# A change to a kernel

A Trainium2 kernel in Tile for eight cores. Each change is traced through the code before it is run; then its result is given, and at the end why.

## The inputs

From the reference program:

~~~python
D_MODEL = 1024
BATCH = 1
SEQ = 512
DEPTH = 1
D_MIX = D_MODEL
POOL_WIDTH = D_MIX // 4
POOL_WINDOWS = (2, 4, 8, 16)
POOL_GROUP = POOL_WIDTH // len(POOL_WINDOWS)
ATT_WIDTH = D_MIX - POOL_WIDTH
HEAD_DIM = 64
N_ATT_HEADS = ATT_WIDTH // HEAD_DIM
DILATED_GROUPS = ((128, 1), (512, 4), (2048, 16))
ATT_BLOCK = 128
N_BUCKETS = 32
MAX_DISTANCE = 2048
N_EXPERTS = 32
TOP_K = 4
D_FF = D_MODEL
SWIGLU_LIMIT = 7.0
SWIGLU_ALPHA = 1.702
MOE_BLOCK = 128
RMS_EPS = 1e-5
NEG_INF = -1e30
kernel_name = 'hybrid_pool_dilated_attn_moe'
_drawn_inputs = setup_float32
def setup_float32(seed: int = 0) -> dict:
    key = jax.random.key(0)
    ks = jax.random.split(key, 16)
    f32 = jnp.float32
    n_in = POOL_WIDTH + 3 * ATT_WIDTH
    nrm = lambda k, shape, scale: jax.random.normal(k, shape, f32) * scale
    return {
        'x': jax.random.normal(ks[0], (BATCH, SEQ, D_MODEL), f32),
        'norm1_g': 1.0 + nrm(ks[1], (DEPTH, D_MODEL), 0.05),
        'w_in': nrm(ks[2], (DEPTH, D_MODEL, n_in), D_MODEL ** -0.5),
        'pool_w': nrm(ks[3], (DEPTH, len(POOL_WINDOWS), POOL_GROUP, POOL_GROUP), POOL_GROUP ** -0.5),
        'pool_scale': 1.0 + nrm(ks[4], (DEPTH, POOL_WIDTH), 0.1),
        'rel_bias': nrm(ks[5], (N_BUCKETS, N_ATT_HEADS), 0.5),
        'w_out': nrm(ks[6], (DEPTH, D_MIX, D_MODEL), D_MIX ** -0.5),
        'norm2_g': 1.0 + nrm(ks[7], (DEPTH, D_MODEL), 0.05),
        'router_w': nrm(ks[8], (DEPTH, D_MODEL, N_EXPERTS), D_MODEL ** -0.5),
        'router_b': nrm(ks[9], (DEPTH, N_EXPERTS), 0.01),
        'w_gate_up': nrm(ks[10], (DEPTH, N_EXPERTS, D_MODEL, 2 * D_FF), D_MODEL ** -0.5),
        'b_gate_up': nrm(ks[11], (DEPTH, N_EXPERTS, 2 * D_FF), 0.02),
        'w_down': nrm(ks[12], (DEPTH, N_EXPERTS, D_FF, D_MODEL), D_FF ** -0.5),
        'b_down': nrm(ks[13], (DEPTH, N_EXPERTS, D_MODEL), 0.02),
        'final_g': 1.0 + nrm(ks[14], (D_MODEL,), 0.05),
    }
def setup_float32(seed=0):
    import zlib
    import numpy as np
    out = dict(_drawn_inputs(seed))
    spreads = {}
    factors = {'b_gate_up': 5.538, 'b_down': 6.299}
    for name, (base, spread) in spreads.items():
        noise = np.random.default_rng([zlib.crc32(name.encode()), seed]).standard_normal(out[name].shape)
        drawn = base * np.exp(spread * noise) if base else spread * noise
        out[name] = __import__('jax').numpy.asarray(drawn.astype(out[name].dtype))
    for name, factor in factors.items():
        out[name] = (out[name] * factor).astype(out[name].dtype)
    return out
def setup_inputs():
    return {k: jnp.asarray(v).astype(jnp.bfloat16) for k, v in setup_float32(0).items()}
~~~

## The kernel

This version passes the check below. Parts that the changes do not touch are left out, as marked.

~~~python
import math
from contextlib import ExitStack
import ml_dtypes
import numpy as np
import concourse.bass as bass
import concourse.tile as tile
from concourse import mybir
from concourse.kernels.custom_comms.operand import get_peer_info
from concourse.libnrt import ArmIdentity
BF = mybir.dt.bfloat16
F32 = mybir.dt.float32
HF = mybir.dt.float16
ALU = mybir.AluOpType
ACT = mybir.ActivationFunctionType
AX = mybir.AxisListType
G8 = [list(range(8))]
CORES = ("core_a", "core_b", "hbm")
CAP = 64
EPS = 1e-5
NEG = -30000.0
WBUFS = 13
DEPTH = 4
N0, N1 = 18, 22
BUCKET_STARTS = [*range(16), 16, 22, 30, 40, 54, 73, 99, 134, 182, 246, 332, 450]
def input_shard_spec():
    return {
        "w_gate_up": (None, CORES, None, None),
        "b_gate_up": (None, CORES, None),
        "w_down": (None, CORES, None, None),
    }
def _bf(a):
    return np.asarray(a, np.float32).astype(ml_dtypes.bfloat16)
# ... lines 33 to 41 left out
        mult = (delta <= 128) + (delta % 4 == 0) + (delta % 16 == 0)
# ... lines 43 to 64 left out
def _const_bf():
    eye = np.eye(128, dtype=np.float32)
    tri = np.zeros((128, 128), np.float32)
    one = np.zeros((128, 128), np.float32)
    for k in range(64):
        one[k, :] = 1.0
        for m in range(128):
            tri[k, m] = 1.0 if k < m % 64 else 0.0
    iota = np.broadcast_to(np.arange(1, CAP + 1, dtype=np.float32)[None], (128, CAP))
    return _bf(np.concatenate([eye, eye[::-1], tri, one, iota], axis=1))
def kernel(tc, ins, outs):
    with ExitStack() as es:
        _Kernel(tc, ins, outs, es).run()
class _Kernel:
    def __init__(self, tc, ins, outs, es):
        self.tc, self.nc, self.ins, self.out = tc, tc.nc, ins, outs[0]
        self.pool = es.enter_context(tc.sbuf_pool(name="main", bufs=1))
        self.wp = es.enter_context(tc.sbuf_pool(name="wts", bufs=1))
        self.psp = es.enter_context(tc.psum_pool(name="ps", bufs=1))
        self.drp = es.enter_context(tc.tile_pool(name="dr", bufs=1, space=bass.MemoryType.DRAM))
    def T(self, shape, dt, name, **kw):
        return self.pool.tile(shape, dt, name=name, **kw)
    def PS(self, dt=F32, last=False):
        return self.psp.tile([128, 512 if dt == F32 else 1024], dt, tag="pl" if last else "ps", bufs=1 if last else 7, name="ps")
    def run(self):
        with self.tc.manual_schedule(engines={mybir.EngineType.PE, mybir.EngineType.SP, mybir.EngineType.Pool}):
            self.body()
    def exchange(self, dst, src, **pattern):
        tc = self.tc
        with tc.collective(replica_groups=G8, shared_outs=[dst], sems=1) as cc:
            (s0,) = cc.sems
            inc = cc.remote_dma_broadcast_einops(dst, src, remote_sem=s0, **pattern)
            cc.wait_inc(s0, inc, acquire=[dst])
    def stream(self):
        ins = self.ins
        for i in range(16):
            e, j = divmod(i, 4)
            t = self.gu[e, j] = self.wp.tile([128, 8, 2, 256], BF, tag="w", bufs=WBUFS, name="gu")
# ... lines 103 to 106 left out
        for i in range(8):
            q, e2 = divmod(i, 2)
            t = self.wp.tile([128, 2, 8, 256], BF, tag="w", bufs=WBUFS, name="wd")
            for ee in range(2):
# ... lines 111 to 113 left out
                for fh in range(2):
                    yield self.wdma(t[:, ee, 4 * fh:4 * fh + 4, :], src[:, 4 * fh:4 * fh + 4, q * 256:(q + 1) * 256])
    def weights(self, upto, after=None):
        while len(self.wq) < upto and next(self.wgen, None) is not None:
            if after is not None:
                self.dep(self.wq[-1], after.ins, "turn")
                after = None
    def dep(self, later, earlier, reason):
        self.tc.add_manual_dep(later, earlier.name, mybir.DependencyInfo(mybir.DependencyClass.Sync, mybir.DependencyReason.DATA), reason=reason)
    def wdma(self, dst, src):
        d = self.nc.sync.dma_start(out=dst, in_=src)
        if len(self.wq) >= DEPTH:
            self.dep(d.ins, self.wq[-DEPTH], "pace")
        self.wq.append(d.ins)
        return d
    def body(self):
        tc, nc, ins, out = self.tc, self.nc, self.ins, self.out
        T, PS = self.T, self.PS
        PE, DVE, SC, POOL, SP = nc.tensor, nc.vector, nc.scalar, nc.gpsimd, nc.sync
        self.gu, self.wd, self.wq, self.wgen = {}, {}, [], self.stream()
        SLOW = dict(allow_slow_non_contiguous=True)
        cbf_d = nc.inline_tensor(_const_bf(), name="cbf")
        oh_d = nc.inline_tensor(_bias_rows(), name="onehot")
        band_d = nc.inline_tensor(_pool_bands(), name="bands")
        def ids(eng):
            pid = eng.partition_id()
            grp = eng.snap(pid // 2)
            odd = eng.snap(pid % 2)
            return pid, grp, odd, eng.snap(grp * 3 + odd * 2), eng.snap(grp * 3 + 1)
# ... lines 143 to 151 left out
        SC.dma_start(out=cbf[:], in_=cbf_d[:, :])
        rowsb = T([8, 128], BF, "rowsb")
        SC.dma_start(out=rowsb[0:8, :], in_=ins["norm1_g"][0].rearrange("(k p) -> k p", p=128))
# ... lines 155 to 157 left out
        ident, flip, tri, ones = (cbf[:, 128 * n:128 * n + 128] for n in range(4))
        iota = cbf[:, 512:512 + CAP]
# ... lines 160 to 162 left out
        for o, src, n in ((0, hA * 64 + 256, 64), (64, hB * 64 + 256, 64), (128, hA * 64 + 1024, 64), (192, hB * 64 + 1024, 64),
                          (256, hA * 64 + 1792, 64)):
            SP.dma_start(out=wraw[:, :, o:o + n], in_=win[:, :, bass.ds(src, n)])
        ppid, pgrp, podd, pA, pB = ids(POOL)
        POOL.dma_start(out=lw[0:32, 0:1], in_=ins["rel_bias"][:, bass.ds(pA, 1)], **SLOW)
        POOL.dma_start(out=lw[0:32, 1:2], in_=ins["rel_bias"][:, bass.ds(pB, 1)], **SLOW)
        oh = T([34, 640], BF, "oh")
        POOL.dma_start(out=oh[:], in_=oh_d[:, :])
# ... lines 171 to 174 left out
        pfill = PS(last=True)
        def fill(n, cols=512, bank=pfill):
            for _ in range(n):
                PE.matmul(bank[:, :cols], wz[:, 0:128], wz[:, :cols], start=True, stop=True)
# ... lines 179 to 186 left out
        bline = self.drp.tile([2, 640], HF, name="bline")
        line = T([2, 640], HF, "line")
# ... lines 189 to 206 left out
        SP.dma_start(out=bline[:], in_=line[:])
        for o, src, n in ((320, hB * 64 + odd * 32 + 1792, 32), (352, grp * 64, 64)):
# ... lines 209 to 211 left out
        SP.dma_start(out=tab[:], in_=bass.AP(tensor=bline[:].tensor, offset=0, ap=[[1, 128], [640, 2], [1, 512]]))
# ... lines 213 to 221 left out
        POOL.dma_start(out=band[:], in_=band_d[bass.ds(ppid, 1)].rearrange("a p b t -> p (a b) t"))
        plw = T([64, 32], BF, "plw")
        POOL.dma_start(out=plw[:], in_=ins["pool_w"][0][bass.ds(pgrp, 1), :, bass.ds(podd * 32, 32)].rearrange("a p d -> p (a d)"), **SLOW)
        pscb = T([128, 1], BF, "pscb")
        DVE.memset(pscb[:], 1.0)
        POOL.dma_start(out=pscb[96:128, :], in_=ins["pool_scale"][0, bass.ds(ppid * 32, 32)].rearrange("(p a) -> p a", a=1), **SLOW)
# ... lines 228 to 232 left out
        SP.dma_start(out=wos[0:64, :, 0, :], in_=wo2[0])
        SP.dma_start(out=wos[0:64, :, 1, :], in_=wo2[2])
        SP.dma_start(out=wos[64:96, :, 0, :], in_=wo2[1, 0:32])
        SP.dma_start(out=wos[64:96, :, 1, :], in_=wo2[1, 32:64])
        SP.dma_start(out=wo[96:128, :, :], in_=wod[0:256, :].rearrange("(r c) n -> c r n", c=32))
# ... lines 238 to 240 left out
        gfb = T([128, 512], BF, "gfb")
# ... lines 242 to 247 left out
        POOL.dma_start(out=rows2[64:72, :], in_=ins["norm2_g"][0].rearrange("(k p) -> k p", p=128))
        POOL.dma_start(out=rows2[0:64, :], in_=ins["b_gate_up"][0].rearrange("e (f p) -> (e f) p", p=128))
        POOL.dma_start(out=rw[:], in_=ins["router_w"][0].rearrange("(k p) e -> p k e", p=128))
        rb = T([128, 32], BF, "rb")
        POOL.dma_start(out=rb[:], in_=ins["router_b"][0].partition_broadcast(128))
        bdn = T([32, 1024], BF, "bdn")
        POOL.dma_start(out=bdn[:], in_=ins["b_down"][0])
# ... lines 255 to 258 left out
        every = T([128, 8, 512], BF, "every", tag="s2")
        gall = T([128, 8, 4], BF, "gall")
        rall = T([128, 8, 1], F32, "rall")
        block = ExitStack()
# ... lines 263 to 282 left out
        def scores(n):
# ... lines 284 to 295 left out
            DVE.reciprocal(rl[:], ll[:])
            DVE.tensor_scalar(pr[:, :w], pr[:, :w], rl[:], None, op0=ALU.mult)
            st[n] = pr
        def transposes(n):
            i, h = items[n]
            w = 128 * (i + 1)
            pr = st[n]
            pt = PS(HF)
            for j in range(i + 1):
                PE.transpose(pt[:, j * 128:(j + 1) * 128], pr[:, j * 128:(j + 1) * 128], identh[:])
            pts = T([128, 512], HF, "pts", bufs=3)
            (DVE.tensor_copy if h else SC.copy)(pts[:, :w], pt[:, :w])
            st[n] = pts
        def values(n):
            i, h = items[n]
            dv = slice(0, 64) if h == 0 else slice(64, 96)
            for j in range(i + 1):
                PE.matmul(mix[dv, i * 128:(i + 1) * 128], vu[:, j, dv], st[n][:, j * 128:(j + 1) * 128], start=j == 0, stop=j == i)
        mine = T([128, 8, 64], HF, "mine")
        mixv = mix[:].rearrange("p (s t) -> p s t", s=8)
        def evac(i):
            DVE.tensor_scalar(mine[:, 2 * i:2 * i + 2, :], mixv[:, 2 * i:2 * i + 2, :], psc[:], None, op0=ALU.mult)
        def vproj(ih):
            ps = PS()
            for ii in range(2):
                i = 2 * ih + ii
                for k in range(8):
                    PE.matmul(ps[:, ii * 160:ii * 160 + 160], hT[:, k, i * 128:(i + 1) * 128], wraw[:, k, 256:416], start=k == 0, stop=k == 7)
            DVE.tensor_tensor(vu[:, 2 * ih:2 * ih + 2, :], ps[:, 0:320].rearrange("p (a b) -> p a b", a=2),
                              rs[:, 2 * ih:2 * ih + 2].unsqueeze(2).to_broadcast([128, 2, 160]), op=ALU.mult)
        vproj(0)
        for n in range(2):
# ... lines 328 to 332 left out
        for i in range(4):
            PE.matmul(psb[0:64, i * 128:(i + 1) * 128], vu[:, i, 96:160], band[:, 0 if i == 0 else 1, :], start=True, stop=i == 0)
            if i:
                PE.matmul(psb[0:64, i * 128:(i + 1) * 128], vu[:, i - 1, 96:160], band[:, 2, :], start=False, stop=True)
        pooled = T([64, 512], HF, "pooled")
        SC.copy(pooled[:], psb[0:64, :])
        for n in range(8):
            transposes(n)
            fill(2, 256)
            if n + 4 < 8:
                scores(n + 4)
            if n == 1:
                PE.matmul(mix[96:128, :], plw[:], pooled[:], start=True, stop=True, tile_position=(0, 96))
            if n:
                values(n - 1)
# ... lines 348 to 350 left out
        evac(0)
        fill(4)
        send0 = cc.remote_dma_broadcast_einops(rec[:], mine[:], remote_sem=cc.sems[0], rearrange="R P S F -> S P R F")
        cc.wait_inc(cc.sems[0], send0, acquire=[rec[:]])
        self.weights(N1, cc.last_trigger)
        pair = T([128, 2, 64], F32, "pair")
        POOL.tensor_tensor(pair[:, 0, :], identf[:, 0:64], identf[:, 64:128], op=ALU.add)
        POOL.tensor_scalar(pair[:, 0, :], pair[:, 0, :], 1.0 / 1024.0, None, op0=ALU.mult)
        POOL.tensor_copy(pair[:, 1, :], pair[:, 0, :])
        pairv = pair[:].rearrange("p a b -> p (a b)")
        prow = PS(BF)
        PE.transpose(prow[:, 0:72], rows2[:], ident[0:72, 0:72])
        cols = T([128, 72], F32, "cols")
        SC.copy(cols[:], prow[:, 0:72])
        upb = T([128, 4, 8], F32, "upb")
        POOL.tensor_scalar(upb[:], cols[:, 0:64].rearrange("p (e g f) -> p e g f", g=2, f=8)[:, :, 1, :], 1.0, None, op0=ALU.add)
        rwg = T([128, 8, 32], F32, "rwg")
        POOL.tensor_tensor(rwg[:], rw[:], cols[:, 64:72].unsqueeze(2).to_broadcast([128, 8, 32]), op=ALU.mult)
        px = [PS(), PS()]
        for c in range(2):
            for r in range(8):
                for h in range(2):
                    PE.matmul(px[c][64 * h:64 * h + 64, 0:256], rec[:, r, :], wo[:, r, 512 * h + 256 * c:512 * h + 256 * c + 256], start=r == 0, stop=False)
            PE.matmul(px[c][:, 0:256], ident, xo[:, 256 * c:256 * c + 256], start=False, stop=True)
        x2 = T([128, 512], F32, "x2")
        junk2 = T([128, 512], BF, "junk2")
        def rstd_of(cols_, name):
            pp = PS()
            for n_, c_ in enumerate(cols_):
                PE.matmul(pp[:, 0:1], pairv, c_, start=n_ == 0, stop=n_ == len(cols_) - 1)
            s2 = T([128, 1], F32, name + "m")
            DVE.tensor_scalar(s2[:], pp[:, 0:1], EPS, None, op0=ALU.add)
            r_ = T([128, 1], F32, name + "r")
            POOL.tensor_tensor(r_[:], s2[:], mhalf[:], op=ALU.pow)
            return r_
        s1 = T([128, 2], F32, "n2s")
        SC.activation(junk2[:, 0:256], px[0][:, 0:256], ACT.Square, accum_out=s1[:, 0:1])
        DVE.tensor_copy(x2[:, 0:256], px[0][:, 0:256])
        SC.activation(junk2[:, 256:512], px[1][:, 0:256], ACT.Square, accum_out=s1[:, 1:2])
        DVE.tensor_copy(x2[:, 256:512], px[1][:, 0:256])
        pxt = PS()
        for c in range(2):
            PE.transpose(pxt[:, c * 128:(c + 1) * 128], x2[:, c * 128:(c + 1) * 128], identf[:])
        rstd2 = rstd_of([s1[:, 0:1], s1[:, 1:2]], "n2")
        h2 = T([128, 512], BF, "h2")
        DVE.scalar_tensor_tensor(h2[:], x2[:], rstd2[:], g2b[:], op0=ALU.mult, op1=ALU.mult)
        send1 = cc.remote_dma_broadcast_einops(every[:], h2[:], remote_sem=cc.sems[1], repeat="R p f -> S p R f")
        for c in range(2, 4):
            PE.transpose(pxt[:, c * 128:(c + 1) * 128], x2[:, c * 128:(c + 1) * 128], identf[:])
        x2t = T([128, 512], F32, "x2t", tag="hn", bufs=2)
        SC.copy(x2t[:], pxt[:])
        plg = PS()
        for kk in range(8):
            h, c = kk // 4, kk % 4
            for dup in range(2):
                PE.matmul(plg[64 * dup:64 * dup + 64, 0:32], x2t[:, c * 128 + 64 * h:c * 128 + 64 * h + 64], rwg[:, kk, :], start=kk == 0, stop=kk == 7)
        lg = T([128, 32], F32, "lg")
        DVE.scalar_tensor_tensor(lg[:], plg[:, 0:32], rstd2[:], rb[:], op0=ALU.mult, op1=ALU.add)
        v8 = T([128, 8], F32, "v8")
        DVE.max(v8[:], lg[:])
        nv = T([128, 1], F32, "nv")
        DVE.tensor_scalar(nv[:], v8[:, 0:1], -1.0, None, op0=ALU.mult)
        ex = T([128, 32], F32, "ex")
        SC.activation(ex[:], lg[:], ACT.Exp, bias=nv[:])
        em = T([128, 32], F32, "em")
        es_ = T([128, 1], F32, "es_")
        DVE.scalar_tensor_tensor(em[:], lg[:], v8[:, 3:4], ex[:], op0=ALU.is_ge, op1=ALU.mult, accum_out=es_[:])
        er = T([128, 1], F32, "er")
        DVE.reciprocal(er[:], es_[:])
        gates = T([128, 8, 4], BF, "gates")
        DVE.tensor_scalar(gates[:], em[:].rearrange("p (s e) -> p s e", s=8), er[:], None, op0=ALU.mult)
        send2 = cc.remote_dma_broadcast_einops(gall[:], gates[:], remote_sem=cc.sems[2], rearrange="R P S F -> S P R F")
        cc.wait_inc(cc.sems[1], send1, acquire=[every[:]])
        cc.wait_inc(cc.sems[2], send2, acquire=[gall[:]])
        gates_sent = cc.last_trigger
        x2b = T([128, 512], F32, "x2b", tag="junk", bufs=2)
        fill(5)
        pgt = PS(BF)
        PE.transpose(pgt[0:32, 0:128], gates[:].rearrange("p s e -> p (s e)"), ident)
        gtt = T([32, 128], BF, "gtt")
        SC.copy(gtt[:], pgt[0:32, 0:128])
        pbd = PS()
        for h in range(2):
            PE.matmul(pbd[64 * h:64 * h + 64, :], gtt[:, 0:64], bdn[:, 512 * h:512 * h + 512], start=True, stop=True)
        DVE.tensor_tensor(x2b[:], pbd[:], x2[:], op=ALU.add)
        fill(3)
        msk = T([128, 8, 4], BF, "msk")
        DVE.tensor_scalar(msk[:], gall[:], 0.0, None, op0=ALU.is_gt)
        ppos = PS()
        PE.matmul(ppos[:, 0:32], tri[0:64, :], msk[0:64].rearrange("p r e -> p (r e)"), start=True, stop=False)
        for r in range(7):
            PE.matmul(ppos[:, 4 * (r + 1):32], ones[0:64, :], msk[0:64, r:r + 1, :].to_broadcast([64, 7 - r, 4]), start=False, stop=r == 6)
        fill(3)
        posm = T([128, 8, 4], BF, "posm")
        self.weights(4 * WBUFS, gates_sent)
        DVE.scalar_tensor_tensor(posm[:].rearrange("p r e -> p (r e)"), ppos[:, 0:32], 1.0, msk[:].rearrange("p r e -> p (r e)"), op0=ALU.add, op1=ALU.mult)
        def onehot(pos):
            P = T([128, 8, 4, CAP], BF, "P", tag="s4")
            for r, n in ((0, 1), (1, 1), (2, 2), (4, 2), (6, 2)):
                DVE.tensor_tensor(P[:, r:r + n].rearrange("p r e s -> p (r e) s"), iota.unsqueeze(1).to_broadcast([128, 4 * n, CAP]),
                                  pos[:, r:r + n, :].rearrange("p r e -> p (r e)").unsqueeze(2).to_broadcast([128, 4 * n, CAP]), op=ALU.is_equal)
            return P
        def gather(P, eighth):
            XT = T([128, 8, 4 * CAP], BF, "XT", tag="s1")
            for cc2 in range(2):
                pg = {(c, h): PS(last=eighth and cc2 == 1 and c + h == 4) for c in (2 * cc2, 2 * cc2 + 1) for h in range(2)}
                for r in range(8):
                    for c in (2 * cc2, 2 * cc2 + 1):
                        for h in range(2):
                            hs = slice(64 * h, 64 * h + 64)
                            PE.matmul(pg[c, h][:, 0:4 * CAP], every[hs, r, c * 128:(c + 1) * 128], P[hs, r].rearrange("p e s -> p (e s)"), start=r == 0, stop=r == 7)
                for lo, hi in ((0, CAP), (CAP, 4 * CAP)) if cc2 else ((0, 4 * CAP),):
                    for c, h in pg:
                        (SC.copy if h else DVE.tensor_copy)(XT[:, 4 * h + c, lo:hi], pg[c, h][:, lo:hi])
            return XT
        P = onehot(posm)
        XT = gather(P, True)
        posr = T([128, 8, 4], F32, "posr")
        DVE.scalar_tensor_tensor(posr[:].rearrange("p r e -> p (r e)"), ppos[:, 0:32], 1.0, msk[:].rearrange("p r e -> p (r e)"), op0=ALU.add, op1=ALU.mult)
        rounds = T([128, 1], F32, "rounds")
        top = T([128, 1], F32, "top")
        roundi = T([128, 1], mybir.dt.int32, "roundi")
        def count_rounds():
            pc = PS()
            PE.matmul(pc[:, 0:32], ones[0:64, :], msk[0:64].rearrange("p r e -> p (r e)"), start=True, stop=True)
            cnt = T([128, 4], F32, "cnt")
            DVE.tensor_reduce(cnt[:], pc[:, 0:32].rearrange("p (r e) -> p e r", r=8), AX.X, ALU.add)
            DVE.tensor_reduce(top[:], cnt[:], AX.X, ALU.max)
            DVE.tensor_scalar(rounds[:], top[:], float(CAP), None, op0=ALU.is_gt)
            for n in range(2, -(-512 // CAP)):
                DVE.scalar_tensor_tensor(rounds[:], top[:], float(n * CAP), rounds[:], op0=ALU.is_gt, op1=ALU.add)
            send3 = cc.remote_dma_broadcast_einops(rall[:], rounds[:], remote_sem=cc.sems[3], repeat="R p f -> S p R f")
            cc.wait_inc(cc.sems[3], send3, acquire=[rall[:]])
            block.close()
            DVE.tensor_reduce(top[:], rall[:].rearrange("p r f -> p (r f)"), AX.X, ALU.max)
            DVE.tensor_copy(roundi[:], top[:])
        def onehots(ee, P, psl, eighth):
            if ee == 0:
                psl.extend((PS(last=eighth), PS()))
            pts = [PS(BF), PS(BF)]
            for r in range(8):
                hs = slice(64 * (r % 2), 64 * (r % 2) + 64)
                PE.transpose(pts[r % 2][0:CAP, (r // 2) * 64:(r // 2) * 64 + 64], P[hs, r, ee, :], ident[hs, hs])
            for r in range(8):
                hs = slice(64 * (r % 2), 64 * (r % 2) + 64)
                PE.matmul(psl[r % 2][0:CAP, ee:ee + 1], P[hs, r, ee, :], gall[hs, r, ee:ee + 1], start=r < 2, stop=r >= 6)
            gv = gat[0:CAP, ee, :].rearrange("p (a b t) -> p b a t", b=2, t=64)
            for b in range(2):
                (SC.copy if b else DVE.tensor_copy)(gv[:, b], pts[b][0:CAP, 0:256].rearrange("p (a t) -> p a t", a=4))
            if ee == 3:
                DVE.tensor_copy(gsl[0:CAP, :], psl[0][0:CAP, 0:4])
                DVE.tensor_tensor(gsl[0:CAP, :], gsl[0:CAP, :], psl[1][0:CAP, 0:4], op=ALU.add)
        gat = T([128, 4, 512], BF, "gat", tag="s5")
        gsl = T([128, 4], F32, "gsl")
        def gateup(e, XT, slot, after):
            gs = T([128, 8, CAP], BF, "gs", bufs=2)
            us = T([128, 8, CAP], BF, "us", bufs=2)
            for j in range(4):
                fs = slice(2 * j, 2 * j + 2)
                wt = slot(j)
                for g in range(2):
                    pgu = PS()
                    for ff in range(2):
                        for k in range(8):
                            PE.matmul(pgu[:, ff * CAP:(ff + 1) * CAP], wt[:, k, g, ff * 128:(ff + 1) * 128],
                                      XT[:, k, e * CAP:(e + 1) * CAP], start=k == 0, stop=k == 7)
                    pv = pgu[:, 0:2 * CAP].rearrange("p (f s) -> p f s", f=2)
                    if g == 0:
                        DVE.tensor_tensor(gs[:, fs, :], pv, cols[:, e * 16 + 2 * j:e * 16 + 2 * j + 2].unsqueeze(2).to_broadcast([128, 2, CAP]), op=ALU.add)
                    else:
                        for ff in range(2):
                            SC.activation(us[:, 2 * j + ff, :], pv[:, ff, :], ACT.Identity, bias=upb[:, e, 2 * j + ff:2 * j + ff + 1])
                after(j)
            DVE.tensor_scalar(gs[:], gs[:], 7.0, None, op0=ALU.min)
            sg = T([128, 8, CAP], BF, "sg", tag="sgd")
            SC.activation(sg[:], gs[:], ACT.Sigmoid, scale=1.702)
            DVE.tensor_tensor(sg[:], sg[:], gs[:], op=ALU.mult)
            DVE.tensor_scalar(us[:], us[:], 8.0, -6.0, op0=ALU.min, op1=ALU.max)
            a = T([128, 8, CAP], BF, f"act{e}")
            DVE.tensor_tensor(a[:], us[:], sg[:], op=ALU.mult)
            return a
        act = []
        psl = []
        def after(e, j):
            if e == 1:
                onehots(j, P, psl, True)
            if e == 2 and j == 0:
                count_rounds()
            self.weights(4 * WBUFS + 16 * e + 4 * (j + 1))
        for e in range(4):
            act.append(gateup(e, XT, lambda j: self.gu[e, j], lambda j: after(e, j)))
        self.weights(96)
        x3 = T([128, 512], F32, "x3", tag="hn", bufs=2)
        s3 = T([128, 2], F32, "n3s")
        xg = T([128, 512], F32, "xg", tag="hn", bufs=2)
        px3 = None
        rs = T([128, 8, 8, 2, 64], BF, "rs", tag="s3")
        snd = [rs[:, q] for q in range(4)]
        rcv = [rs[:, 4 + q] for q in range(4)]
        sums = {}
        def presum(q):
            sums[q] = T([128, 2, 64], BF, "sm", bufs=2)
            half = T([128, 4, 128], F32, "half", tag="junk", bufs=2)
            rv = rcv[q].rearrange("p r k t -> p r (k t)")
            POOL.tensor_tensor(half[:], rv[:, 0:4, :], rv[:, 4:8, :], op=ALU.add)
            POOL.tensor_tensor(half[:, 0:2, :], half[:, 0:2, :], half[:, 2:4, :], op=ALU.add)
            POOL.tensor_tensor(sums[q][:].rearrange("p k t -> p (k t)"), half[:, 0, :], half[:, 1, :], op=ALU.add)
        def reduce(q):
            h, a = divmod(q, 2)
            hs = slice(64 * h, 64 * h + 64)
            cs = slice(256 * a, 256 * a + 256)
            if q < 3:
                sm = sums[q]
                for kk in range(2):
                    PE.matmul(px3[hs, 256 * a + 128 * kk:256 * a + 128 * kk + 128], sm[:, kk, :], ident, start=True, stop=True)
            else:
                for kk in range(2):
                    for r in range(8):
                        PE.matmul(px3[hs, 256 * a + 128 * kk:256 * a + 128 * kk + 128], rcv[q][:, r, kk, :], ident, start=r == 0, stop=r == 7)
            DVE.tensor_tensor(x3[hs, cs], px3[hs, cs], x2b[hs, cs], op=ALU.add)
            POOL.tensor_tensor(xg[hs, cs], x3[hs, cs], gfb[hs, cs], op=ALU.mult)
            SC.activation(junk2[hs, cs], x3[hs, cs], ACT.Square, accum_out=s3[hs, a:a + 1])
        def down(e, a, wt):
            py = PS()
            for f in range(8):
                PE.matmul(py[0:CAP, 0:256], a[:, f, :], wt[:, f, :], start=f == 0, stop=f == 7)
            yg = T([128, 256], BF, "yg", bufs=3)
            if e % 2:
                DVE.tensor_scalar(yg[0:CAP, :], py[0:CAP, 0:256], gsl[0:CAP, e:e + 1], None, op0=ALU.mult)
            else:
                SC.activation(yg[0:CAP, :], py[0:CAP, 0:256], ACT.Copy, scale=gsl[0:CAP, e:e + 1])
            return yg
        def combine(e, yg, po):
            for kk in range(2):
                PE.matmul(po[kk][:], yg[0:CAP, kk * 128:(kk + 1) * 128], gat[0:CAP, e, :], start=e == 0, stop=e == 3)
        def tokens(bank):
            return bank[:].rearrange("p (s t) -> p s t", s=8)
        def finish(q, e, yg, po):
            combine(e, yg, po)
            if e == 3:
                DVE.tensor_copy(snd[q][:, :, 0, :], tokens(po[0]))
                SC.copy(snd[q][:, :, 1, :], tokens(po[1]))
                self.exchange(rcv[q], snd[q], rearrange="R P S a b -> S P R a b")
        pend = None
        for q in range(4):
            po = [PS(), PS()]
            for e in range(4):
                yg = down(e, act[e], self.wd[q, e])
                if pend:
                    finish(*pend)
                pend = (q, e, yg, po)
                if q and e == 3:
                    presum(q - 1)
                if q == 2 and e == 1:
                    px3 = PS(last=True)
                if q >= 2 and e == 1:
                    reduce(q - 2)
        finish(*pend)
        spare = PS()
        fill(2, bank=spare)
        reduce(2)
        fill(4, bank=spare)
        self.overflow(roundi, posr, onehot, gather, onehots, gateup, down, combine, tokens, snd, rcv, ident, x2b, x3, xg, gfb, s3, junk2)
        reduce(3)
        rstd3 = rstd_of([s3[:, 0:1], s3[:, 1:2]], "n3")
        y = T([128, 512], BF, "y")
        DVE.tensor_scalar(y[:, 0:256], xg[:, 0:256], rstd3[:], None, op0=ALU.mult)
        SC.activation(y[:, 256:512], xg[:, 256:512], ACT.Copy, scale=rstd3[:])
        fin = T([128, 8, 512], BF, "fin", tag="s2")
        oview = out[0].rearrange("(r t) (h c) -> h t r c", r=8, h=2)
        pa_of = {a.logical: a.pa for a in (ArmIdentity(k, n=128) for k in range(128))}
        with tc.collective(replica_groups=G8, shared_outs=[fin[:]], sems=3) as cc:
            for arm in tc.SwitchCoreId([mybir.EngineType.Pool, mybir.EngineType.SP, mybir.EngineType.Activation], n=128):
                rank = arm.logical % 8
                base = arm.logical - rank
                if rank:
                    peer = get_peer_info(arm.pa, pa_of[base])
                    cc.remote_dma(fin[:, rank, :], y[:], remote_sem=cc.sems[(rank - 1) // 3], pid=peer.peer_pid, routing_id=peer.peer_routing_id, dma_engine_mask=peer.peer_dma_mask)
                else:
                    cc.wait_entry_barrier(synchronizes=[fin[:]])
                    for h in range(2):
                        hs = slice(64 * h, 64 * h + 64)
                        (SP if h else SC).dma_start(out=oview[h, :, 0:1], in_=y[hs, :].unsqueeze(1))
                    for n in range(3):
                        ranks = range(3 * n + 1, min(3 * n + 4, 8))
                        total = sum(bin(get_peer_info(pa_of[base + r], arm.pa).peer_dma_mask).count("1") for r in ranks)
                        sl = slice(ranks[0], ranks[-1] + 1)
                        cc.wait_inc(cc.sems[n], total, acquire=[fin[:, sl, :]])
                        for h in range(2):
                            hs = slice(64 * h, 64 * h + 64)
                            (SP if h else SC).dma_start(out=oview[h, :, sl], in_=fin[hs, sl, :])
    def overflow(self, roundi, posr, onehot, gather, onehots, gateup, down, combine, tokens, snd, rcv, ident, x2b, x3, xg, gfb, s3, junk2):
        tc, nc, ins, PS = self.tc, self.nc, self.ins, self.PS
        PE, DVE, SC, POOL, SP = nc.tensor, nc.vector, nc.scalar, nc.gpsimd, nc.sync
        n = nc.values_load(roundi[0:1, 0:1], min_val=0, max_val=-(-512 // CAP) - 1, skip_runtime_bounds_check_because="a count of thresholds passed")
        with tc.If(n > 0):
            for q in range(4):
                POOL.memset(snd[q], 0.0)
            with tc.For_i(0, n):
                DVE.tensor_scalar(posr[:], posr[:], -float(CAP), None, op0=ALU.add)
                P = onehot(posr)
                XT = gather(P, False)
                acts, psl = [], []
                for e in range(4):
                    src = ins["w_gate_up"][0, e].rearrange("(k p) c -> p k c", p=128)
                    def slot(j):
                        t = self.wp.tile([128, 8, 2, 256], BF, tag="w", bufs=WBUFS, name="gu")
                        for g in range(2):
                            SP.dma_start(out=t[:, :, g, :], in_=src[:, :, g * 1024 + 256 * j:g * 1024 + 256 * j + 256])
                        return t
                    acts.append(gateup(e, XT, slot, lambda j: None))
                    onehots(e, P, psl, False)
                for q in range(4):
                    po = [PS(), PS()]
                    for e in range(4):
                        t = self.wp.tile([128, 2, 8, 256], BF, tag="w", bufs=WBUFS, name="wd")
                        SP.dma_start(out=t[:, 0], in_=ins["w_down"][0, e].rearrange("(f p) c -> p f c", p=128)[:, :, q * 256:(q + 1) * 256])
                        combine(e, down(e, acts[e], t[:, 0]), po)
                    for kk in range(2):
                        DVE.tensor_tensor(snd[q][:, :, kk, :], snd[q][:, :, kk, :], tokens(po[kk]), op=ALU.add)
            for q in range(4):
                h, a = divmod(q, 2)
                hs, cs = slice(64 * h, 64 * h + 64), slice(256 * a, 256 * a + 256)
                self.exchange(rcv[0], snd[q], rearrange="R P S a b -> S P R a b")
                px = PS()
                for kk in range(2):
                    for r in range(8):
                        PE.matmul(px[hs, 128 * kk:128 * kk + 128], rcv[0][:, r, kk, :], ident, start=r == 0, stop=r == 7)
                to = x3 if q < 3 else x2b
                DVE.tensor_tensor(to[hs, cs], to[hs, cs], px[hs, 0:256], op=ALU.add)
                if q < 3:
                    POOL.tensor_tensor(xg[hs, cs], x3[hs, cs], gfb[hs, cs], op=ALU.mult)
                    SC.activation(junk2[hs, cs], x3[hs, cs], ACT.Square, accum_out=s3[hs, a:a + 1])
~~~

## The check

Each version is built for the chip and then run in the instruction-level simulator with its race detector on. The run must end, and the outputs must be finite and agree with the reference within bounds. A version can fail by a data race, a semaphore race, a deadlock, NaN or inf, wrong values, a read of memory that it has not written, or a refusal by the build. The simulator fills memory that was never written with NaN and refuses most reads of bytes that still belong to an earlier tile. Tile gives a tile its slot at its first write; tiles of one tag take their slots in the order in which the code first writes them, while other ready work may be reordered; a deadlock over slots is found when the kernel is built.

## Change 1, to the kernel above

~~~diff
--- before.py
+++ after.py
@@ -450,10 +450,10 @@
                 DVE.tensor_tensor(P[:, r:r + n].rearrange("p r e s -> p (r e) s"), iota.unsqueeze(1).to_broadcast([128, 4 * n, CAP]),
                                   pos[:, r:r + n, :].rearrange("p r e -> p (r e)").unsqueeze(2).to_broadcast([128, 4 * n, CAP]), op=ALU.is_equal)
             return P
-        def gather(P, eighth):
+        def gather(P):
             XT = T([128, 8, 4 * CAP], BF, "XT", tag="s1")
             for cc2 in range(2):
-                pg = {(c, h): PS(last=eighth and cc2 == 1 and c + h == 4) for c in (2 * cc2, 2 * cc2 + 1) for h in range(2)}
+                pg = {(c, h): PS(last=cc2 == 1 and c + h == 4) for c in (2 * cc2, 2 * cc2 + 1) for h in range(2)}
                 for r in range(8):
                     for c in (2 * cc2, 2 * cc2 + 1):
                         for h in range(2):
@@ -464,7 +464,7 @@
                         (SC.copy if h else DVE.tensor_copy)(XT[:, 4 * h + c, lo:hi], pg[c, h][:, lo:hi])
             return XT
         P = onehot(posm)
-        XT = gather(P, True)
+        XT = gather(P)
         posr = T([128, 8, 4], F32, "posr")
         DVE.scalar_tensor_tensor(posr[:].rearrange("p r e -> p (r e)"), ppos[:, 0:32], 1.0, msk[:].rearrange("p r e -> p (r e)"), op0=ALU.add, op1=ALU.mult)
         rounds = T([128, 1], F32, "rounds")
@@ -484,25 +484,29 @@
             block.close()
             DVE.tensor_reduce(top[:], rall[:].rearrange("p r f -> p (r f)"), AX.X, ALU.max)
             DVE.tensor_copy(roundi[:], top[:])
-        def onehots(ee, P, psl, eighth):
-            if ee == 0:
-                psl.extend((PS(last=eighth), PS()))
+        def transposed(pv, gv, to, psl, col):
             pts = [PS(BF), PS(BF)]
             for r in range(8):
                 hs = slice(64 * (r % 2), 64 * (r % 2) + 64)
-                PE.transpose(pts[r % 2][0:CAP, (r // 2) * 64:(r // 2) * 64 + 64], P[hs, r, ee, :], ident[hs, hs])
+                PE.transpose(pts[r % 2][0:CAP, (r // 2) * 64:(r // 2) * 64 + 64], pv(hs, r), ident[hs, hs])
             for r in range(8):
                 hs = slice(64 * (r % 2), 64 * (r % 2) + 64)
-                PE.matmul(psl[r % 2][0:CAP, ee:ee + 1], P[hs, r, ee, :], gall[hs, r, ee:ee + 1], start=r < 2, stop=r >= 6)
-            gv = gat[0:CAP, ee, :].rearrange("p (a b t) -> p b a t", b=2, t=64)
+                PE.matmul(psl[r % 2][0:CAP, col:col + 1], pv(hs, r), gv(hs, r), start=r < 2, stop=r >= 6)
+            tv = to.rearrange("p (a b t) -> p b a t", b=2, t=64)
             for b in range(2):
-                (SC.copy if b else DVE.tensor_copy)(gv[:, b], pts[b][0:CAP, 0:256].rearrange("p (a t) -> p a t", a=4))
+                (SC.copy if b else DVE.tensor_copy)(tv[:, b], pts[b][0:CAP, 0:256].rearrange("p (a t) -> p a t", a=4))
+        def slot_gates(to, psl, n):
+            DVE.tensor_copy(to, psl[0][0:CAP, 0:n])
+            DVE.tensor_tensor(to, to, psl[1][0:CAP, 0:n], op=ALU.add)
+        def onehots(ee):
+            if ee == 0:
+                psl.extend((PS(last=True), PS()))
+            transposed(lambda hs, r: P[hs, r, ee, :], lambda hs, r: gall[hs, r, ee:ee + 1], gat[0:CAP, ee, :], psl, ee)
             if ee == 3:
-                DVE.tensor_copy(gsl[0:CAP, :], psl[0][0:CAP, 0:4])
-                DVE.tensor_tensor(gsl[0:CAP, :], gsl[0:CAP, :], psl[1][0:CAP, 0:4], op=ALU.add)
+                slot_gates(gsl[0:CAP, :], psl, 4)
         gat = T([128, 4, 512], BF, "gat", tag="s5")
         gsl = T([128, 4], F32, "gsl")
-        def gateup(e, XT, slot, after):
+        def gateup(xt, gbias, ubias, name, slot, after):
             gs = T([128, 8, CAP], BF, "gs", bufs=2)
             us = T([128, 8, CAP], BF, "us", bufs=2)
             for j in range(4):
@@ -513,32 +517,32 @@
                     for ff in range(2):
                         for k in range(8):
                             PE.matmul(pgu[:, ff * CAP:(ff + 1) * CAP], wt[:, k, g, ff * 128:(ff + 1) * 128],
-                                      XT[:, k, e * CAP:(e + 1) * CAP], start=k == 0, stop=k == 7)
+                                      xt(k), start=k == 0, stop=k == 7)
                     pv = pgu[:, 0:2 * CAP].rearrange("p (f s) -> p f s", f=2)
                     if g == 0:
-                        DVE.tensor_tensor(gs[:, fs, :], pv, cols[:, e * 16 + 2 * j:e * 16 + 2 * j + 2].unsqueeze(2).to_broadcast([128, 2, CAP]), op=ALU.add)
+                        DVE.tensor_tensor(gs[:, fs, :], pv, gbias[:, 2 * j:2 * j + 2].unsqueeze(2).to_broadcast([128, 2, CAP]), op=ALU.add)
                     else:
                         for ff in range(2):
-                            SC.activation(us[:, 2 * j + ff, :], pv[:, ff, :], ACT.Identity, bias=upb[:, e, 2 * j + ff:2 * j + ff + 1])
+                            SC.activation(us[:, 2 * j + ff, :], pv[:, ff, :], ACT.Identity, bias=ubias[:, 2 * j + ff:2 * j + ff + 1])
                 after(j)
             DVE.tensor_scalar(gs[:], gs[:], 7.0, None, op0=ALU.min)
             sg = T([128, 8, CAP], BF, "sg", tag="sgd")
             SC.activation(sg[:], gs[:], ACT.Sigmoid, scale=1.702)
             DVE.tensor_tensor(sg[:], sg[:], gs[:], op=ALU.mult)
             DVE.tensor_scalar(us[:], us[:], 8.0, -6.0, op0=ALU.min, op1=ALU.max)
-            a = T([128, 8, CAP], BF, f"act{e}")
+            a = T([128, 8, CAP], BF, name)
             DVE.tensor_tensor(a[:], us[:], sg[:], op=ALU.mult)
             return a
         act = []
         psl = []
         def after(e, j):
             if e == 1:
-                onehots(j, P, psl, True)
+                onehots(j)
             if e == 2 and j == 0:
                 count_rounds()
             self.weights(4 * WBUFS + 16 * e + 4 * (j + 1))
         for e in range(4):
-            act.append(gateup(e, XT, lambda j: self.gu[e, j], lambda j: after(e, j)))
+            act.append(gateup(lambda k: XT[:, k, e * CAP:(e + 1) * CAP], cols[:, e * 16:e * 16 + 8], upb[:, e, :], f"act{e}", lambda j: self.gu[e, j], lambda j: after(e, j)))
         self.weights(96)
         x3 = T([128, 512], F32, "x3", tag="hn", bufs=2)
         s3 = T([128, 2], F32, "n3s")
@@ -548,10 +552,10 @@
         snd = [rs[:, q] for q in range(4)]
         rcv = [rs[:, 4 + q] for q in range(4)]
         sums = {}
-        def presum(q):
+        def presum(q, src):
             sums[q] = T([128, 2, 64], BF, "sm", bufs=2)
             half = T([128, 4, 128], F32, "half", tag="junk", bufs=2)
-            rv = rcv[q].rearrange("p r k t -> p r (k t)")
+            rv = src.rearrange("p r k t -> p r (k t)")
             POOL.tensor_tensor(half[:], rv[:, 0:4, :], rv[:, 4:8, :], op=ALU.add)
             POOL.tensor_tensor(half[:, 0:2, :], half[:, 0:2, :], half[:, 2:4, :], op=ALU.add)
             POOL.tensor_tensor(sums[q][:].rearrange("p k t -> p (k t)"), half[:, 0, :], half[:, 1, :], op=ALU.add)
@@ -570,15 +574,15 @@
             DVE.tensor_tensor(x3[hs, cs], px3[hs, cs], x2b[hs, cs], op=ALU.add)
             POOL.tensor_tensor(xg[hs, cs], x3[hs, cs], gfb[hs, cs], op=ALU.mult)
             SC.activation(junk2[hs, cs], x3[hs, cs], ACT.Square, accum_out=s3[hs, a:a + 1])
-        def down(e, a, wt):
+        def down(a, wt, gate, on_dve):
             py = PS()
             for f in range(8):
                 PE.matmul(py[0:CAP, 0:256], a[:, f, :], wt[:, f, :], start=f == 0, stop=f == 7)
             yg = T([128, 256], BF, "yg", bufs=3)
-            if e % 2:
-                DVE.tensor_scalar(yg[0:CAP, :], py[0:CAP, 0:256], gsl[0:CAP, e:e + 1], None, op0=ALU.mult)
+            if on_dve:
+                DVE.tensor_scalar(yg[0:CAP, :], py[0:CAP, 0:256], gate, None, op0=ALU.mult)
             else:
-                SC.activation(yg[0:CAP, :], py[0:CAP, 0:256], ACT.Copy, scale=gsl[0:CAP, e:e + 1])
+                SC.activation(yg[0:CAP, :], py[0:CAP, 0:256], ACT.Copy, scale=gate)
             return yg
         def combine(e, yg, po):
             for kk in range(2):
@@ -595,12 +599,12 @@
         for q in range(4):
             po = [PS(), PS()]
             for e in range(4):
-                yg = down(e, act[e], self.wd[q, e])
+                yg = down(act[e], self.wd[q, e], gsl[0:CAP, e:e + 1], e % 2)
                 if pend:
                     finish(*pend)
                 pend = (q, e, yg, po)
                 if q and e == 3:
-                    presum(q - 1)
+                    presum(q - 1, rcv[q - 1])
                 if q == 2 and e == 1:
                     px3 = PS(last=True)
                 if q >= 2 and e == 1:
@@ -609,8 +613,66 @@
         spare = PS()
         fill(2, bank=spare)
         reduce(2)
-        fill(4, bank=spare)
-        self.overflow(roundi, posr, onehot, gather, onehots, gateup, down, combine, tokens, snd, rcv, ident, x2b, x3, xg, gfb, s3, junk2)
+        n = nc.values_load(roundi[0:1, 0:1], min_val=0, max_val=-(-512 // CAP) - 1, skip_runtime_bounds_check_because="a count of thresholds passed")
+        with tc.If(n > 0):
+            for q in range(4):
+                POOL.memset(snd[q], 0.0)
+            with tc.For_i(0, n):
+                DVE.tensor_scalar(posr[:], posr[:], -float(CAP), None, op0=ALU.add)
+                with tc.For_i(0, 4) as e:
+                    pe = T([128, 8], F32, "pe")
+                    DVE.tensor_copy(pe[:].unsqueeze(2), posr[:, :, bass.ds(e, 1)])
+                    ge = T([128, 8], BF, "ge")
+                    DVE.tensor_copy(ge[:].unsqueeze(2), gall[:, :, bass.ds(e, 1)])
+                    gb = T([128, 8], F32, "gb")
+                    DVE.tensor_copy(gb[:], cols[:, bass.ds(e * 16, 8)])
+                    ub = T([128, 8], F32, "ub")
+                    DVE.tensor_copy(ub[:].unsqueeze(1), upb[:, bass.ds(e, 1), :])
+                    Pe = T([128, 8, CAP], BF, "Pe", tag="s4")
+                    DVE.tensor_tensor(Pe[:], iota.unsqueeze(1).to_broadcast([128, 8, CAP]), pe[:].unsqueeze(2).to_broadcast([128, 8, CAP]), op=ALU.is_equal)
+                    Xe = T([128, 8, CAP], BF, "Xe", tag="s1")
+                    for c in range(4):
+                        pg = [PS(), PS()]
+                        for r in range(8):
+                            for h in range(2):
+                                hs = slice(64 * h, 64 * h + 64)
+                                PE.matmul(pg[h][:, 0:CAP], every[hs, r, c * 128:(c + 1) * 128], Pe[hs, r, :], start=r == 0, stop=r == 7)
+                        for h in range(2):
+                            (SC.copy if h else DVE.tensor_copy)(Xe[:, 4 * h + c, :], pg[h][:, 0:CAP])
+                    pslx = [PS(), PS()]
+                    gate = T([128, 512], BF, "gatx")
+                    gslx = T([128, 1], F32, "gslx")
+                    transposed(lambda hs, r: Pe[hs, r, :], lambda hs, r: ge[hs, r:r + 1], gate[0:CAP, :], pslx, 0)
+                    slot_gates(gslx[0:CAP, :], pslx, 1)
+                    src = ins["w_gate_up"][0, bass.ds(e, 1)].rearrange("a (k p) c -> p (a k) c", p=128)
+                    def slot(j):
+                        t = self.wp.tile([128, 8, 2, 256], BF, tag="w", bufs=WBUFS, name="gu")
+                        for g in range(2):
+                            SP.dma_start(out=t[:, :, g, :], in_=src[:, :, g * 1024 + 256 * j:g * 1024 + 256 * j + 256])
+                        return t
+                    ax = gateup(lambda k: Xe[:, k, :], gb, ub, "actx", slot, lambda j: None)
+                    for q in range(4):
+                        po = [PS(), PS()]
+                        t = self.wp.tile([128, 2, 8, 256], BF, tag="w", bufs=WBUFS, name="wd")
+                        SP.dma_start(out=t[:, 0], in_=ins["w_down"][0, bass.ds(e, 1)].rearrange("a (f p) c -> p (a f) c", p=128)[:, :, q * 256:(q + 1) * 256])
+                        yg = down(ax, t[:, 0], gslx[0:CAP, :], True)
+                        for kk in range(2):
+                            PE.matmul(po[kk][:], yg[0:CAP, kk * 128:(kk + 1) * 128], gate[0:CAP, :], start=True, stop=True)
+                            DVE.tensor_tensor(snd[q][:, :, kk, :], snd[q][:, :, kk, :], tokens(po[kk]), op=ALU.add)
+            for q in range(4):
+                h, a = divmod(q, 2)
+                hs, cs = slice(64 * h, 64 * h + 64), slice(256 * a, 256 * a + 256)
+                self.exchange(rcv[0], snd[q], rearrange="R P S a b -> S P R a b")
+                presum(q, rcv[0])
+                px = PS()
+                for kk in range(2):
+                    PE.matmul(px[hs, 128 * kk:128 * kk + 128], sums[q][:, kk, :], ident, start=True, stop=True)
+                to = x3 if q < 3 else x2b
+                DVE.tensor_tensor(to[hs, cs], to[hs, cs], px[hs, 0:256], op=ALU.add)
+                if q < 3:
+                    POOL.tensor_tensor(xg[hs, cs], x3[hs, cs], gfb[hs, cs], op=ALU.mult)
+                    SC.activation(junk2[hs, cs], x3[hs, cs], ACT.Square, accum_out=s3[hs, a:a + 1])
+        fill(3, bank=PS())
         reduce(3)
         rstd3 = rstd_of([s3[:, 0:1], s3[:, 1:2]], "n3")
         y = T([128, 512], BF, "y")
@@ -639,45 +701,3 @@
                         for h in range(2):
                             hs = slice(64 * h, 64 * h + 64)
                             (SP if h else SC).dma_start(out=oview[h, :, sl], in_=fin[hs, sl, :])
-    def overflow(self, roundi, posr, onehot, gather, onehots, gateup, down, combine, tokens, snd, rcv, ident, x2b, x3, xg, gfb, s3, junk2):
-        tc, nc, ins, PS = self.tc, self.nc, self.ins, self.PS
-        PE, DVE, SC, POOL, SP = nc.tensor, nc.vector, nc.scalar, nc.gpsimd, nc.sync
-        n = nc.values_load(roundi[0:1, 0:1], min_val=0, max_val=-(-512 // CAP) - 1, skip_runtime_bounds_check_because="a count of thresholds passed")
-        with tc.If(n > 0):
-            for q in range(4):
-                POOL.memset(snd[q], 0.0)
-            with tc.For_i(0, n):
-                DVE.tensor_scalar(posr[:], posr[:], -float(CAP), None, op0=ALU.add)
-                P = onehot(posr)
-                XT = gather(P, False)
-                acts, psl = [], []
-                for e in range(4):
-                    src = ins["w_gate_up"][0, e].rearrange("(k p) c -> p k c", p=128)
-                    def slot(j):
-                        t = self.wp.tile([128, 8, 2, 256], BF, tag="w", bufs=WBUFS, name="gu")
-                        for g in range(2):
-                            SP.dma_start(out=t[:, :, g, :], in_=src[:, :, g * 1024 + 256 * j:g * 1024 + 256 * j + 256])
-                        return t
-                    acts.append(gateup(e, XT, slot, lambda j: None))
-                    onehots(e, P, psl, False)
-                for q in range(4):
-                    po = [PS(), PS()]
-                    for e in range(4):
-                        t = self.wp.tile([128, 2, 8, 256], BF, tag="w", bufs=WBUFS, name="wd")
-                        SP.dma_start(out=t[:, 0], in_=ins["w_down"][0, e].rearrange("(f p) c -> p f c", p=128)[:, :, q * 256:(q + 1) * 256])
-                        combine(e, down(e, acts[e], t[:, 0]), po)
-                    for kk in range(2):
-                        DVE.tensor_tensor(snd[q][:, :, kk, :], snd[q][:, :, kk, :], tokens(po[kk]), op=ALU.add)
-            for q in range(4):
-                h, a = divmod(q, 2)
-                hs, cs = slice(64 * h, 64 * h + 64), slice(256 * a, 256 * a + 256)
-                self.exchange(rcv[0], snd[q], rearrange="R P S a b -> S P R a b")
-                px = PS()
-                for kk in range(2):
-                    for r in range(8):
-                        PE.matmul(px[hs, 128 * kk:128 * kk + 128], rcv[0][:, r, kk, :], ident, start=r == 0, stop=r == 7)
-                to = x3 if q < 3 else x2b
-                DVE.tensor_tensor(to[hs, cs], to[hs, cs], px[hs, 0:256], op=ALU.add)
-                if q < 3:
-                    POOL.tensor_tensor(xg[hs, cs], x3[hs, cs], gfb[hs, cs], op=ALU.mult)
-                    SC.activation(junk2[hs, cs], x3[hs, cs], ACT.Square, accum_out=s3[hs, a:a + 1])
~~~

### Trace

1. Hunks in order.
 - `gather` loses `eighth`; the main call always uses `last=cc2 == 1 and c + h == 4` (tag "pl").
 - `onehots` splits into `transposed`, `slot_gates` and a short `onehots(ee)`; touches banks `pts`, `psl`, and SBUF `gat`, `gsl`.
 - `gateup` takes `xt`, `gbias`, `ubias` and a tile name.
 - `presum` takes its source; tags "sm" and "junk".
 - `down` takes a gate column and an engine flag.
 - `overflow` becomes inline code in `body`: an If, a round loop, a nested `tc.For_i(0, 4) as e`, new tiles `pe`, `ge`, `gb`, `ub`, `Pe` (s4), `Xe` (s1), `gatx`, `gslx`, `actx`; then four exchanges with `presum(q, rcv[0])`.
 - `fill(4, bank=spare)` becomes `fill(3, bank=PS())` after the If.

2. Main path. The old call was `gather(P, True)`, so `c + h == 4` with cc2 = 1 picks (3, 1), unchanged. `onehots(j)` reads the closure names `P` and `psl`. `body` binds `P` once, at `P = onehot(posm)`; the inlined loop uses `Pe` and `pslx`. `psl = []` precedes the first call. `cols[:, e * 16:e * 16 + 8]` sliced by `2 * j:2 * j + 2` gives e*16 + 2j, the old index; for e = 3, j = 3 that is 54:56. `upb[:, e, :]` is [128, 8] and `2 * j + ff` stays below 8. The lambdas over `e` are called within the same trip, so late binding does no harm.

3. Names. Inlining binds, among others, `n`, `px`, `src`, `h`, `a`, `hs`, `cs`, `t`, `po` and `e` in `body`. Does a closure used later read one? `reduce` reads `px3`, `x3`, `xg`, `x2b`, `rcv`, `sums` and has its own `h`, `a`, `hs`. `rstd_of` uses `n_` and `c_`. `gate` inside `down` is a parameter. The last collective rebinds `n` itself. No such capture is found.

4. Does the new path execute? Four picks for each of 512 tokens over 32 experts average 64 per expert, which is CAP, so some expert almost surely exceeds 64 and n is at least 1. All cores take the same n, since `top` is the max over `rall`. The block must therefore be right.

5. Round arithmetic. `posr` holds position + 1 where masked in, else 0. Round 1 subtracts 64: 65..128 become 1..64, unselected tokens become -64, and early ones are at most 0. Round 2 leaves 129..192. `iota` is 1..64, so `Pe` selects the right tokens. The subtraction is outside the e loop, hence once per round.

6. Dynamic slices, e = 0, 1, 3. `posr[:, :, bass.ds(e, 1)]` is [128, 8, 1] against `pe[:].unsqueeze(2)`, the same shape; `gall` into `ge` likewise. `cols[:, bass.ds(e * 16, 8)]` gives 0:8, 16:24, 48:56, inside 72 columns. `upb[:, bass.ds(e, 1), :]` is [128, 1, 8] against `ub[:].unsqueeze(1)`. All offsets are element multiples in F32 or BF, so the Trainium skill's start-alignment rule for SBUF holds. On DRAM, `[0, bass.ds(e, 1)]` keeps a size-1 axis `a`, folded by `(a k)`, as `band_d` is folded by `(a b)`; the sharded axis holds 4 experts and e reaches 3.

7. Gather per expert. `pg[h]` has one bank per row half, with `start=r == 0, stop=r == 7`: 8 matmuls of 64 columns. The h = 0 and h = 1 matmuls are on different row tiles, and the Trainium skill's PSUM page says two row tiles must not write one bank at once; here each half has its own tile, so that is met. `Xe[:, 4 * h + c, :]` for c = 0..3, h = 0..1 fills all 8 slices before `xt(k)` reads them.

8. `transposed` on `Pe`. Parity r % 2 selects both the half and the bank, so each bank sees one row tile. Is only half of the token set covered? Token t of source r is duplicated at partitions 0:64 and 64:128, so one half per r is enough, as in the main path. `pslx[r % 2]` has start at r = 0, 1 and stop at r = 6, 7. `to.rearrange` on `gate[0:CAP, :]` gives [64, 2, 4, 64], and both b values write, so all 512 columns of 64 partitions exist before `gate[0:CAP, :]` is a moving operand. `slot_gates(gslx[0:CAP, :], pslx, 1)` writes [64, 1], and its add has one PSUM input.

9. PSUM slots, seven in tag "ps". First writes per expert: eight `pg` tiles in four pairs, `pts` two, `pslx` two, eight `pgu`, then per q one `py` and two `po`. A `pg` pair, `pts` and `pslx` together are six. Each is drained by DVE or SC copies that need nothing later on PE. `px3` sits in "pl" and is not requested in the block. `spare` has no use after `fill(2, bank=spare)`, so its slot frees. No cycle appears.

10. Weight slots, tag "w", 13. Per expert 4 gu plus 4 wd, eight tiles, all used on PE in the order in which SP issues them. The DMA waits for earlier readers; the next trip waits through the loop edge. `t[:, 0]` is written and only that half is read.

11. `combine` replaced: `po[kk]` is [128, 512] from `yg` [64, 128] and `gate` [64, 512], `start=True, stop=True`, then added to `snd[q]` per expert. `snd` is zeroed by Pool once before the rounds. Rounding in BF now occurs per expert; adding zero rounds nothing, and a token gets at most four nonzero overflow terms per core, so the error is of the size already present in `snd`.

12. Exchange tail. `presum(q, rcv[0])` asks for "sm" (2 slots) and "junk" (2 slots). Is "junk" exhausted, with `x2b` held to `reduce(3)`? One slot is `x2b`; the other takes `half`, whose last access is Pool's third add, so the next `half` can follow. "sm": `sums[2]` was read by `reduce(2)` before the If, and each new one ends at its own two matmuls. `reduce(3)` uses `rcv[3]`, which the If does not overwrite, and not `sums`. The matmul `sums[q][:, kk, :]` [128, 64] against `ident` writes `px[hs, ...]` 64 by 128, the form in `reduce`.

13. Does the next exchange overwrite `rcv[0]` while Pool still reads it? `exchange` declares `shared_outs=[dst]` and the Pool reads are traced accesses of the same tile, as the PE reads were; Tile orders accesses by tile history. Pool reads SBUF only, so the PSUM ban on GpSimd is kept.

14. `Xe` in s1 and `Pe` in s4 stay under the old maxima of those tags. New bytes per partition are gatx 1024, actx 1024 and about 150 for the small tiles, some 2.2 KiB before padding. The total cannot be formed, because many tiles are in left-out lines. This stays a residual risk of a build refusal.

15. `fill(3, bank=PS())` evaluates `PS()` once; 512 columns of `wz` into a whole bank, legal, and the result is unread. `rstd_of` later takes another of the seven slots.

16. Weighing. No certain fault was found. The riskiest new access is Pool's `presum(q, rcv[0])` inside the If, with its "junk" slot beside a live `x2b`; the line `half = T([128, 4, 128], F32, "half", tag="junk", bufs=2)` closes it, since one slot suffices. The register-indexed copies in the nested loop come next, closed by the bounds in step 6. The forecast is a pass, with space in SBUF the main remaining doubt.

Verdict before the run: it passes the check (chance of passing: 80 in 100).

### Result

The version passed the check.

## Why change 1 passed

A near version deadlocked:

~~~text
concourse.bass_interp.DeadlockException: Deadlock detected!
Tile ps_1946 (needed by I-1905, BassTileConditionalBlock from kernel.py::617) is waiting for a slot of tag 'ps' (without tag= or offset=, a tile's tag is its name) of pool 'ps' (bufs=7); only 1 of that tag's slots is held (by ps_1890), but this control-flow block can't start until as many are free as its body uses.
If the tiles on a line above must be live at the same time, raise bufs= for their tag or give some of them another tag.
Core 0, ins I-2355, InstMatmult from kernel.py::178 deadlocked waiting for instruction I-1905, BassTileConditionalBlock from kernel.py::617 to start in instruction I-2355
[cut]
~~~

From that version to this one:

~~~diff
--- before.py
+++ after.py
@@ -673,5 +673,5 @@
                     POOL.tensor_tensor(xg[hs, cs], x3[hs, cs], gfb[hs, cs], op=ALU.mult)
                     SC.activation(junk2[hs, cs], x3[hs, cs], ACT.Square, accum_out=s3[hs, a:a + 1])
-        fill(3, bank=spare)
+        fill(3, bank=PS())
         reduce(3)
         rstd3 = rstd_of([s3[:, 0:1], s3[:, 1:2]], "n3")
~~~

The place that could most easily have broken is the tag "ps" around `with tc.If(n > 0):`. The message gives the rule for a tag of which the body uses no tile written before the block: the control-flow block cannot start until as many slots of the tag are free as its body uses. Tag "ps" has seven slots, by `bufs=1 if last else 7`, and the message says that the block cannot start while even one slot is held, so its body needs all seven.

`spare = PS()` is first written by `fill(2, bank=spare)` before the If. In the near version `fill(3, bank=spare)` comes after it, so the tile's last access lies beyond the block. The slot cannot be released until that fill runs, and the fill, on manually ordered PE, comes after the block. The message shows this loop: `ps_1946` waits for a slot, `ps_1890` holds one, and an `InstMatmult` from `fill`'s matmul line waits for the block to start. The message does not name the variable, but the diff does: the one line that differs takes away only the use of `spare` after the block, and the version then passes, so `ps_1890` is `spare`.

Here `fill(3, bank=PS())` takes a new tile after the block. The last use of `spare` is then `fill(2, bank=spare)`, so all seven slots can drain. `px3`, live across the block for `reduce(3)`, sits in tag "pl" through `px3 = PS(last=True)` and takes no "ps" slot.

On a chip. No chip run of this version is shown, and a pass in the simulator leaves that open.

The trace in hindsight. The forecast was right. Step 9 decided it with "`spare` has no use after `fill(2, bank=spare)`, so its slot frees" and with `px3` in "pl". It weighed only tiles live together inside the body, six, and missed that the block needs all seven slots free before it starts; the message supplies that rule. Step 15 saw the new `PS()` but treated it only as legal. Step 9's "eight `pgu`" is right: four j times two g. Step 16 ranked "Pool's `presum(q, rcv[0])`" as the riskiest access and did not weigh a "ps" tile held across the If, which is the fault of the near run. Step 14's "about 150 for the small tiles" is too high: `pe`, `ge`, `gb`, `ub` and `gslx` take 32 + 16 + 32 + 32 + 4 = 116 bytes per partition, so the new bytes are about 2.1 KiB. Step 4's count of rounds was a likelihood, not shown by the run. The pass settles step 14's doubt over space.

To carry over. When a block whose body needs all the slots of a PSUM tag is placed between two uses of a tile, check that no tile of that tag written before the block and not used in it is used after it, counting the slots that the whole body needs at its start and not only those live together.
